# A change to a kernel

A Trainium2 kernel in Tile. Each change is traced through the code before it is run; then its result is given, and at the end why.

## The inputs

From the reference program:

~~~python
D_MODEL = 2048
BATCH = 1
SEQ = 1024
DEPTH = 1
GRID_W = 64
CTX_LEN = 256
N_MOD = 6
ATT_HEADS = 8
ATT_HEAD_DIM = 64
ATT_V_DIM = 2 * ATT_HEAD_DIM
QK_WIDTH = ATT_HEADS * 2 * ATT_HEAD_DIM
ATT_WIDTH = ATT_HEADS * ATT_V_DIM
Q_BLOCK = 128
ROPE_BASE = 10000.0
AXIS_ROT = ATT_HEAD_DIM // 2
POOL_WINDOWS = (2, 4, 8, 16)
POOL_GROUPS = len(POOL_WINDOWS)
POOL_WIDTH = D_MODEL // 4
POOL_GROUP_DIM = POOL_WIDTH // POOL_GROUPS
CONV_WIDTH = D_MODEL // 4
CONV_K = 3
MIX_WIDTH = ATT_WIDTH + POOL_WIDTH + CONV_WIDTH
IN_WIDTH = 2 * QK_WIDTH + ATT_WIDTH + POOL_WIDTH + 3 * CONV_WIDTH
SPLIT_POINTS = (QK_WIDTH, 2 * QK_WIDTH, 2 * QK_WIDTH + ATT_WIDTH,
                2 * QK_WIDTH + ATT_WIDTH + POOL_WIDTH,
                2 * QK_WIDTH + ATT_WIDTH + POOL_WIDTH + CONV_WIDTH,
                2 * QK_WIDTH + ATT_WIDTH + POOL_WIDTH + 2 * CONV_WIDTH)
N_EXPERTS = 16
EXPERT_FF = 1024
CAP_FACTOR = 2
EPS = 1e-6
kernel_name = 'hybrid_parallel_group_dit_block'
def setup_inputs(seed: int = 0) -> dict:
    key = jax.random.key(seed)
    ks = jax.random.split(key, 24)
    nrm = lambda k, s: jax.random.normal(k, s, jnp.float32)
    D, L = D_MODEL, DEPTH
    return {
        'x': nrm(ks[0], (BATCH, SEQ, D)),
        'c': nrm(ks[1], (BATCH, D)),
        'ctx': nrm(ks[2], (BATCH, CTX_LEN, D)),
        'c_ctx': nrm(ks[3], (D,)),
        'w_ada': nrm(ks[4], (L, D, N_MOD * D)) * (0.5 * D ** -0.5),
        'b_ada': nrm(ks[5], (L, N_MOD * D)) * 0.02,
        'norm1_g': 1.0 + 0.02 * nrm(ks[6], (L, D)),
        'norm2_g': 1.0 + 0.02 * nrm(ks[7], (L, D)),
        'w_in': nrm(ks[8], (L, D, IN_WIDTH)) * D ** -0.5,
        'w_out': nrm(ks[9], (L, MIX_WIDTH, D)) * MIX_WIDTH ** -0.5,
        'lambda_q1': 0.1 * nrm(ks[10], (L, ATT_HEAD_DIM)),
        'lambda_k1': 0.1 * nrm(ks[11], (L, ATT_HEAD_DIM)),
        'lambda_q2': 0.1 * nrm(ks[12], (L, ATT_HEAD_DIM)),
        'lambda_k2': 0.1 * nrm(ks[13], (L, ATT_HEAD_DIM)),
        'subln_g': 1.0 + 0.02 * nrm(ks[14], (L, ATT_V_DIM)),
        'pool_w': nrm(ks[15], (L, POOL_GROUPS, POOL_GROUP_DIM, POOL_GROUP_DIM)) * POOL_GROUP_DIM ** -0.5,
        'pool_scale': 1.0 + 0.1 * nrm(ks[16], (L, POOL_WIDTH)),
        'conv_w': nrm(ks[17], (L, CONV_K, CONV_WIDTH)) * CONV_K ** -0.5,
        'w_router': nrm(ks[18], (L, D, N_EXPERTS)) * D ** -0.5,
        'w_gate': nrm(ks[19], (L, N_EXPERTS, D, EXPERT_FF)) * D ** -0.5,
        'w_up': nrm(ks[20], (L, N_EXPERTS, D, EXPERT_FF)) * D ** -0.5,
        'w_down': nrm(ks[21], (L, N_EXPERTS, EXPERT_FF, D)) * EXPERT_FF ** -0.5,
        'final_g': 1.0 + 0.02 * nrm(ks[22], (D,)),
    }
def setup_inputs(seed=0):
    import zlib
    import numpy as np
    out = dict(_drawn_inputs(seed))
    spreads = {}
    factors = {'norm1_g': 6.595,
     'norm2_g': 28.19,
     'lambda_q1': 200.0,
     'lambda_k1': 2.9,
     'lambda_q2': 47.152,
     'lambda_k2': 25.696,
     'subln_g': 174.259,
     'pool_scale': 22.465,
     'final_g': 22.914,
     'ctx': 2.851,
     'c_ctx': 4.211}
    for name, (base, spread) in spreads.items():
        noise = np.random.default_rng([zlib.crc32(name.encode()), seed]).standard_normal(out[name].shape)
        drawn = base * np.exp(spread * noise) if base else spread * noise
        out[name] = __import__('jax').numpy.asarray(drawn.astype(out[name].dtype))
    for name, factor in factors.items():
        out[name] = (out[name] * factor).astype(out[name].dtype)
    return out
~~~

## The kernel

This version passes the check below. Parts that the changes do not touch are left out, as marked.

~~~python
from contextlib import ExitStack
import numpy as np
import concourse.bass as bass
import concourse.tile as tile
from concourse import mybir
from concourse._compat import with_exitstack
F32 = mybir.dt.float32
F32R = mybir.dt.float32r
BF16 = mybir.dt.bfloat16
I32 = mybir.dt.int32
U32 = mybir.dt.uint32
AF = mybir.ActivationFunctionType
ALU = mybir.AluOpType
AX = mybir.AxisListType.X
PSUM = bass.MemoryType.PSUM
DRAM = bass.MemoryType.DRAM
P = 128
D = 2048
KT = D // P
SEQ = 1024
CTX = 256
NKEY = CTX + SEQ
NA = 768
QB = 256
NQB = SEQ // QB
HEADS = 8
NE = 16
CAP = 128
FF = 1024
NFT = FF // P
EPS = 1e-6
POOL_WINDOWS = (2, 4, 8, 16)
OFF_Q, OFF_K, OFF_V, OFF_P, OFF_GB, OFF_GC, OFF_X = 0, 1024, 2048, 3072, 3584, 4096, 4608
LAM_INIT = 0.2
# ... lines 35 to 60 left out
def bcast(ap, n=P):
    return bass.AP(tensor=ap.tensor, offset=ap.offset, ap=[[0, n]] + [list(a) for a in ap.ap])
def raw(ap):
    return ap.bitcast(F32)
class Pools:
    def __init__(self, tc):
        self.tc = tc
        self.open = {}
    def __call__(self, name, bufs=1, side=None, space=None):
        kw = {}
        if side:
            kw["side"] = side
        if space is not None:
            kw["space"] = space
        if space is not DRAM:
            kw["reuse_waits"] = "tile"
        g = self.tc.tile_pool(name=name, bufs=bufs, **kw)
        p = g.__enter__()
        self.open[name] = g
        return p
    def close(self, *names):
        for n in names:
            self.open.pop(n).__exit__(None, None, None)
    def close_all(self):
        for n in list(self.open)[::-1]:
            self.close(n)
def nosync(tc, later, earlier):
    if earlier is not None:
        tc.add_manual_dep(later.ins, earlier.ins.name,
                          mybir.DependencyInfo(mybir.DependencyClass.NoSync, mybir.DependencyReason.DATA),
                          reason="accumulation groups of one bank in order")
def block_kernel(tc, I, out, dbg=None):
# ... lines 93 to 96 left out
    def mm(o, l, r, start=True, stop=True):
        return pe.matmul(o, l, r, start=start, stop=stop, skip_group_check=True)
    dr = mk("dram", space=DRAM)
    kS = [dr.tile([P, 2, NKEY], F32R, name=f"kS{h}") for h in range(HEADS)]
    qS = [dr.tile([P, 2, SEQ], F32R, name=f"qS{h}") for h in range(HEADS)]
    vS = [dr.tile([P, 2, NKEY], F32R, name=f"vS{h}") for h in range(HEADS)]
    pS = [dr.tile([P, SEQ], F32, name=f"pS{g}") for g in range(4)]
    gbS = [dr.tile([P, SEQ], F32, name=f"gbS{g}") for g in range(4)]
    zS = [dr.tile([P, SEQ], F32, name=f"zS{g}") for g in range(4)]
    mixS = [dr.tile([KT, P, QB], F32, name=f"mixS{b}") for b in range(NQB)]
    ssS = [dr.tile([HEADS, QB], F32, name=f"ssS{b}") for b in range(NQB)]
    sclS = [dr.tile([HEADS * 2, P], F32, name=f"sclS{b}") for b in range(NQB)]
    rowS = dr.tile([48, P], F32, name="rowS")
    acc = dr.tile([SEQ, D], F32, name="acc")
    h2S = dr.tile([SEQ, D], F32, name="h2S")
    cp = mk("const", side="left")
    cst = cp.tile([P, 163], F32, name="cst")
# ... lines 114 to 121 left out
    vecs = adump.tile([P, 512], F32, name="vecs", tag="dump")
# ... lines 123 to 133 left out
    colA = cp.tile([P, P], F32, name="colA")
    colB = cp.tile([P, 49], F32, name="colB")
# ... lines 136 to 141 left out
    st = cp.tile([P, KT, 32], F32, name="st")
    neglam = cp.tile([P, 1], F32, name="neglam")
    mods = cp.tile([P, 6, KT], F32, name="mods")
    modc = cp.tile([P, 2, KT], F32, name="modc")
    a_x = cp.tile([P, KT], F32, name="a_x")
    a_c = cp.tile([P, KT], F32, name="a_c")
    s0C = cp.tile([P, NQB, HEADS, 2], F32, name="s0C")
    lsm = cp.tile([P, 8], F32, name="lsm")
    def hc_tile(name):
        return hC.tile([P, 4, QB], F32R, name=name, tag="hc")
    ptr = mk("ptr", bufs=2, side="left", space=PSUM)
    def tr_bank(name, pool=None):
        return (pool or ptr).tile([P, 512], F32, name=name, tag="tr")
# ... lines 155 to 175 left out
    def ada_block(m, j):
        pm = pada.tile([P, 512], F32, name="ada_ps", tag="ada")
        for hb in range(2):
            c0 = m * D + j * 512 + hb * 256
            for u in range(4):
                pool = adap if ada_n[0] % 3 == 0 else ada2[0]
                ada_n[0] += 1
                wt = pool.tile([P, 4, 256], F32, name="ada_w", tag="ada_w")
# ... lines 184 to 187 left out
        sb = adump.tile([P, 512], F32, name="ada_s", tag="dump")
        act.copy(sb, pm)
        pc = pada.tile([P, 512], F32, name="ada_pc", tag="ada")
# ... lines 191 to 193 left out
        ks = slice(4 * j, 4 * j + 4)
# ... lines 195 to 200 left out
    def ada_late(m, j):
        a = adap.tile([P, 1024], F32, name="ada_a", tag="ada_a", bufs=1)
        for k in range(KT):
            wt = adap.tile([P, 1024], F32, name="ada_w", tag="ada_w")
            sp.dma_start(wt, w_ada[k * P:(k + 1) * P, m * D + j * 1024:m * D + (j + 1) * 1024])
            if k == 0:
                dve.tensor_scalar(a, wt, st[:, k, 0:1], None, op0=ALU.mult)
            else:
                dve.scalar_tensor_tensor(a, wt, st[:, k, 0:1], a, op0=ALU.mult, op1=ALU.add)
        pc = pada.tile([P, 512], F32, name="ada_pc", tag="ada")
        for q in range(8):
            mm(pc[:, q:q + 1], a[:, q * P:(q + 1) * P], onec)
        ks = slice(8 * j, 8 * j + 8)
# ... lines 214 to 216 left out
    xcT = xc_pool.tile([P, KT, CTX], F32, name="xcT")
    xT = [ring.tile([P, NA], F32, name=f"xT{k}") for k in range(KT)]
    rst = cp.tile([P, 24], F32, name="rst")
    ssq = cp.tile([P, 48], F32, name="ssq")
    def rms_stats(xt, j, dump):
        n = D // len(dump)
        for i, d in enumerate(dump):
            act.activation(d, xt[:, i * n:(i + 1) * n], AF.Square, accum_out=ssq[:, j + 24 * i:j + 24 * i + 1])
        if len(dump) > 1:
            dve.tensor_tensor(ssq[:, j:j + 1], ssq[:, j:j + 1], ssq[:, j + 24:j + 25], op=ALU.add)
        dve.tensor_scalar(ssq[:, j:j + 1], ssq[:, j:j + 1], 1.0 / D, EPS, op0=ALU.mult, op1=ALU.add)
        gp.tensor_tensor(rst[:, j:j + 1], ssq[:, j:j + 1], mhalf[:, 0:1], op=ALU.pow)
    def norm_tile(pool, src, j, name):
        xt = pool.tile([P, D], F32, name=name, tag="xn")
        sp.dma_start(xt, src)
        dump = [adump.tile([P, D // 2], BF16, name="dump", tag="dump") for _ in range(2)]
        rms_stats(xt, j, dump)
        dve.tensor_scalar(xt, xt, rst[:, j:j + 1], None, op0=ALU.mult)
        return xt
    for i in range(8):
        src = I["x"][0, i * P:(i + 1) * P] if i < 6 else I["ctx"][0, (i - 6) * P:(i - 5) * P]
        xt = norm_tile(xn_pool, src, i, "xt")
        for g in range(4):
            t = pga.tile([P, 512], F32, name="trx", tag="gx1")
# ... lines 241 to 243 left out
            if i < 6:
                for q in range(4):
                    k = 4 * g + q
                    eng = act.copy if q % 2 == 0 else dve.tensor_copy
                    eng(xT[k][:, i * P:(i + 1) * P], t[:, q * P:(q + 1) * P])
            else:
                eng = act.copy if g % 2 == 0 else dve.tensor_copy
                eng(xcT[:, 4 * g:4 * g + 4, (i - 6) * P:(i - 5) * P], t.rearrange("p (k n) -> p k n", n=P))
    mk.close("xn")
# ... lines 253 to 255 left out
    def modulate(j):
        ch, cl = hc_tile(f"hch{j}"), hc_tile(f"hcl{j}")
        hc[j] = (ch, cl)
        for q in range(4):
            k = 4 * j + q
            hi = ring.tile([P, NA], F32R, name=f"hxh{k}")
            lo = ring.tile([P, NA], F32R, name=f"hxl{k}")
# ... lines 263 to 269 left out
    def w_unit(wap, k0, c0, pool, rbufs, sbufs, lo_eng):
        r = pool.tile([P, 8, P], F32, name="w_raw", tag="w_raw", bufs=rbufs)
        sp.dma_start(r, wap[k0 * P:(k0 + 8) * P, c0:c0 + P].rearrange("(k p) n -> p k n", p=P))
        s = pool.tile([P, 2, 8, P], F32R, name="w_split", tag="w_split", bufs=sbufs)
        act.copy(s[:, 0], r)
        lo_eng.tensor_tensor(s[:, 1], r, raw(s[:, 0]), op=ALU.subtract)
        return s
    w_in = I["w_in"][0]
    class ChunkA:
        def __init__(self, off, with_ctx):
            self.off, self.with_ctx = off, with_ctx
            self.x1 = pga.tile([P, 512], F32, name="g_x1", tag="gx1")
            self.x2 = pga.tile([P, 256], F32, name="g_x2", tag="gx2")
            self.c = pga.tile([P, 256], F32, name="g_c", tag="gc", bufs=1) if with_ctx else None
            self.u = {}
# ... lines 285 to 307 left out
    cosA = ev.tile([P, NA], F32, name="cosA")
    sinA = ev.tile([P, NA], F32, name="sinA")
    sp.dma_start(cosA, I["rope"][0, :, 0:NA])
    sp.dma_start(sinA, I["rope"][1, :, 0:NA])
    def hl_store(src, n, scale, dst, pool, bufs):
        p = pool.tile([P, 2, 512], F32R, name="e_hl", tag="e_hl", bufs=bufs)
        act.activation(p[:, 0, :n], src, AF.Copy, scale=scale)
        if scale == 1.0:
            dve.tensor_tensor(p[:, 1, :n], src, raw(p[:, 0, :n]), op=ALU.subtract)
        else:
            dve.scalar_tensor_tensor(p[:, 1, :n], src, scale, raw(p[:, 0, :n]), op0=ALU.mult, op1=ALU.subtract)
        sp.dma_start(raw(dst), raw(p[:, :, :n]))
    def rope_start(ps, n, pool, bufs):
        r = pool.tile([P, 512], F32, name="e_raw", tag="e_raw", bufs=3)
        act.copy(r[:, :n], ps)
        sw = pool.tile([P, 512], F32, name="e_sw", tag="e_sw", bufs=2)
        for b in range(4):
            act.copy(sw[32 * b:32 * b + 32, :n], ps[32 * (b ^ 1):32 * (b ^ 1) + 32])
        return r, sw
    def rope_end(r, sw, n, cos, sin, scale, dst, pool, bufs):
        dve.tensor_tensor(r[:, :n], r[:, :n], cos, op=ALU.mult)
        gp.tensor_tensor(sw[:, :n], sw[:, :n], sin, op=ALU.mult)
        dve.tensor_tensor(r[:, :n], r[:, :n], sw[:, :n], op=ALU.add)
        hl_store(r[:, :n], n, scale, dst, pool, bufs)
    later = []
    def run_later(keep=0):
        while len(later) > keep:
            later.pop(0)()
    def evac_k(h, ps, n, tok0, cos, sin, pool, bufs):
        r, sw = rope_start(ps, n, pool, bufs)
        later.append(lambda: rope_end(r, sw, n, cos, sin, 1.0, kS[h][:, :, CTX + tok0:CTX + tok0 + n], pool, bufs))
    def evac_q(h, ps, n, tok0, cos, sin, pool, bufs):
        r, sw = rope_start(ps, n, pool, bufs)
        later.append(lambda: rope_end(r, sw, n, cos, sin, 0.125, qS[h][:, :, tok0:tok0 + n], pool, bufs))
    def evac_v(h, ps, n, key0, pool, bufs):
        r = pool.tile([P, 512], F32, name="e_raw", tag="e_raw", bufs=3)
        act.copy(r[:, :n], ps)
        t = tr_bank("trV")
        for q in range(n // P):
            pe.transpose(t[:, q * P:(q + 1) * P], r[:, q * P:(q + 1) * P], ident)
        hl_store(t[:, :n], n, 1.0, vS[h][:, :, key0:key0 + n], pool, bufs)
    def evac_plain(ps, n, dst, pool):
        r = pool.tile([P, 512], F32, name="e_raw", tag="e_raw", bufs=3)
        act.copy(r[:, :n], ps)
        sp.dma_start(dst, r[:, :n])
    def finish_k(c, h):
        evac_k(h, c.x1, 512, 0, cosA[:, 0:512], sinA[:, 0:512], ev, 1)
        evac_k(h, c.x2, 256, 512, cosA[:, 512:NA], sinA[:, 512:NA], ev, 1)
        hl_store(c.c, CTX, 1.0, kS[h][:, :, 0:CTX], ev, 1)
    def finish_v(c, h):
        evac_v(h, c.c, CTX, 0, ev, 1)
        evac_v(h, c.x1, 512, CTX, ev, 1)
        evac_v(h, c.x2, 256, CTX + 512, ev, 1)
    def run_chunk(off, with_ctx):
        c = ChunkA(off, with_ctx)
        for k in range(KT):
            c.step(k)
        run_later()
        return c
    ada_left = [(m, j) for m in (2, 3, 4, 5) for j in range(2)]
    def next_ada():
        if ada_left:
            ada_late(*ada_left.pop(0))
# ... lines 371 to 382 left out
    def prep_b():
        for j in range(4):
            hb.append((hc_tile(f"hbh{j}"), hc_tile(f"hbl{j}")))
        for i in range(2):
            xt = xb_pool.tile([P, D], F32, name="xt_b", tag="xn")
            sp.dma_start(xt, I["x"][0, NA + i * P:NA + (i + 1) * P])
            dump = [xb_pool.tile([P, D // 2], BF16, name="dump_b", tag="dump") for _ in range(2)]
# ... lines 390 to 392 left out
            for j in range(4):
# ... lines 394 to 398 left out
                for q in range(4):
# ... lines 400 to 402 left out
                    sc = xb_pool.tile([P, P], F32, name="xb_t", tag="xb_t", bufs=2)
# ... lines 404 to 413 left out
    for g in range(4):
# ... lines 415 to 421 left out
        gcr = ev.tile([P, NA], F32, name="gcr", tag="gcr")
# ... lines 423 to 434 left out
    mrow = ev.tile([48, P], F32, name="mrow")
    act.copy(mrow, t[0:48, 0:P])
    sp.dma_start(rowS, mrow)
    mk.close("xb", "ev", "adap", "wA", "hA", "pga", "pada")
    wB = mk("wB", bufs=1, side="left")
    evB = mk("evB", bufs=1, side="left")
    pgm = mk("pgm", bufs=1, side="left", space=PSUM)
    gm = pgm.tile([P, 512], F32, name="gm")
    psc = mk("psc", bufs=1, side="right", space=PSUM)
    sc = psc.tile([P, 2 * NKEY], F32, name="sc")
    ksp = mk("ksp", bufs=3, side="right")
    vsp = mk("vsp", bufs=1, side="right")
    qsp = mk("qsp", bufs=2, side="right")
    ep = mk("ep", bufs=2, side="right")
    wtp = mk("wtp", bufs=1, side="right")
    wring = wtp.ring(24 * 1024)
    asm = mk("asm", bufs=2, side="right")
    jobs, unit_list, unit_tiles = [], [], {}
    pos = {"job": 0, "unit": 0, "tick": 0, "gen": None, "half": 0}
    due = []
    LOOK = 3
    def add_job(wap, c0, order, parts, finish, start=None, hook=None):
        jobs.append((order, parts, finish, start, hook))
        unit_list.extend((wap, c0, u) for u in order)
    def next_unit():
        i = pos["unit"]
        pos["unit"] += 1
        for j in range(i, min(i + LOOK, len(unit_list))):
            if j not in unit_tiles:
                wap, c0, u = unit_list[j]
                unit_tiles[j] = w_unit(wap, u * 8, c0, wB, 4, 4, gp)
        return unit_tiles.pop(i)
    def gemm256(order, parts, finish, start, hook):
        if start:
            start()
        half = pos["half"]
        pos["half"] = 1 - half
        o = gm[:, half * QB:(half + 1) * QB]
        n = 0
        for u in order:
            s = next_unit()
            for kk in range(8):
                k = u * 8 + kk
                hi, lo = parts()[k // 4]
                for wl, hh in ((0, hi), (0, lo), (1, hi)):
                    mm(o, s[:, wl, kk, :], hh[:, k % 4, :], start=(n == 0), stop=(n == 3 * KT - 1))
                    n += 1
                if hook and kk % 4 == 3:
                    hook()
                yield
        finish(o)
    def run_due(everything=False):
        while due and (everything or due[0][0] <= pos["tick"]):
            due.pop(0)[1]()
    def after(n, f):
        due.append((pos["tick"] + n, f))
        due.sort(key=lambda d: d[0])
    def fill(n):
        for _ in range(n):
            if pos["gen"] is None:
                if pos["job"] == len(jobs):
                    break
                pos["gen"] = gemm256(*jobs[pos["job"]])
                pos["job"] += 1
                next(pos["gen"])
            else:
                try:
                    next(pos["gen"])
                except StopIteration:
                    pos["gen"] = None
            pos["tick"] += 1
            run_due()
    cosB = evB.tile([P, QB], F32, name="cosB")
    sinB = evB.tile([P, QB], F32, name="sinB")
    sp.dma_start(cosB, I["rope"][0, :, NA:SEQ])
    sp.dma_start(sinB, I["rope"][1, :, NA:SEQ])
    class EvB:
        def tile(self, shape, dt, name, tag, bufs):
            return evB.tile([P, 2, QB] if len(shape) == 3 else [P, QB], dt, name=name, tag=tag, bufs=bufs)
    evb = EvB()
    NB = SEQ - NA
    def parts_b():
        return hb
    def b_k(h, ps):
        r, sw = rope_start(ps, NB, evb, 1)
        after(8, lambda: rope_end(r, sw, NB, cosB, sinB, 1.0, kS[h][:, :, CTX + NA:NKEY], evb, 1))
    def b_v(h, ps):
        r = evb.tile([P, 512], F32, name="e_raw", tag="e_raw", bufs=3)
        act.copy(r, ps)
        def rest():
            t = tr_bank("trV")
            for q in range(2):
                pe.transpose(t[:, q * P:(q + 1) * P], r[:, q * P:(q + 1) * P], ident)
            hl_store(t[:, :NB], NB, 1.0, vS[h][:, :, CTX + NA:NKEY], evb, 1)
        after(6, rest)
    def b_q(h, ps):
        r, sw = rope_start(ps, NB, evb, 1)
        after(8, lambda: rope_end(r, sw, NB, cosB, sinB, 0.125, qS[h][:, :, NA:SEQ], evb, 1))
    def b_p(g, ps):
        evac_plain(ps, NB, pS[g][:, NA:SEQ], evb)
    def b_gb(g, ps):
        evac_plain(ps, NB, gbS[g][:, NA:SEQ], evb)
    gcr_b = {}
    def b_gc(g, ps):
        gcr_b[g] = evB.tile([P, QB], F32, name="gcrb", tag="gcrb")
        act.copy(gcr_b[g], ps)
    def b_x(g, ps):
        r = gcr_b.pop(g)
        dve.tensor_tensor(r, r, ps, op=ALU.mult)
        sp.dma_start(zS[g][:, NA:SEQ], r)
        for b in range(NQB):
            for f in (pool_load, conv_load):
                after(16 * b + (6 if f is pool_load else 14), (lambda f=f, b=b: after(12, f(g, b))))
    pw = evB.tile([P, 4, P], F32, name="pw")
    sp.dma_start(pw, I["pool_w"][0].rearrange("g c d -> c g d"))
    HALO = 8
    WP = QB + 2 * HALO
    def pool_load(g, b):
        t0 = b * QB
        x = evB.tile([P, WP], F32, name="pl_x", tag="pl_x", bufs=3)
        a, e = max(t0 - HALO, 0), min(t0 + QB + HALO, SEQ)
        if a > t0 - HALO:
            gp.memset(x[:, 0:HALO], 0.0)
        if e < t0 + QB + HALO:
            gp.memset(x[:, WP - HALO:WP], 0.0)
        sp.dma_start(x[:, a - t0 + HALO:e - t0 + HALO], pS[g][:, a:e])
        cn = evB.tile([P, QB], F32, name="pl_c", tag="pl_c", bufs=3)
        sp.dma_start(cn, bcast(I["inv_cnt"][g, t0:t0 + QB]))
        return lambda: pool_block(g, b, x, cn)
    def pool_block(g, b, x, cn):
        w = POOL_WINDOWS[g]
        y = evB.tile([P, WP], F32, name="pl_y", tag="pl_y", bufs=3)
        gp.tensor_tensor(y[:, 1:WP], x[:, 0:WP - 1], x[:, 1:WP], op=ALU.add)
        lo, hi, sh = 1, WP, 1
        while 2 * sh < w:
            y2 = evB.tile([P, WP], F32, name="pl_y", tag="pl_y", bufs=3)
            gp.tensor_tensor(y2[:, lo + sh:hi - sh], y[:, lo:hi - 2 * sh], y[:, lo + 2 * sh:hi], op=ALU.add)
            lo, hi, sh, y = lo + sh, hi - sh, 2 * sh, y2
        m = y[:, HALO:HALO + QB]
        gp.tensor_tensor(m, m, cn, op=ALU.mult)
        gp.tensor_tensor(m, m, x[:, HALO:HALO + QB], op=ALU.subtract)
        def rest():
            t = tr_bank("trp")
            mm(t[:, 0:QB], pw[:, g], m)
            o = evB.tile([P, QB], F32, name="e_out", tag="e_out", bufs=2)
            act.activation(o, t[:, 0:QB], AF.Copy, scale=psc_col[:, g:g + 1])
            sp.dma_start(mixS[b][8 + g], o)
        after(12, rest)
    def conv_load(g, b):
        t0 = b * QB
        W = QB + 2
        z = evB.tile([P, W], F32, name="cv_z", tag="pl_x", bufs=3)
        a, e = max(t0 - 1, 0), min(t0 + QB + 1, SEQ)
        if a > t0 - 1:
            gp.memset(z[:, 0:1], 0.0)
        if e < t0 + QB + 1:
            gp.memset(z[:, W - 1:W], 0.0)
        sp.dma_start(z[:, a - t0 + 1:e - t0 + 1], zS[g][:, a:e])
        gb = evB.tile([P, QB], F32, name="cv_b", tag="pl_c", bufs=3)
        sp.dma_start(gb, gbS[g][:, t0:t0 + QB])
        return lambda: conv_block(g, b, z, gb)
    def conv_block(g, b, z, gb):
        y = evB.tile([P, QB], F32, name="e_out", tag="e_out", bufs=2)
        act.activation(y, z[:, 0:QB], AF.Copy, scale=cw_col[:, g:g + 1])
        dve.scalar_tensor_tensor(y, z[:, 1:1 + QB], cw_col[:, 4 + g:5 + g], y, op0=ALU.mult, op1=ALU.add)
        dve.scalar_tensor_tensor(y, z[:, 2:2 + QB], cw_col[:, 8 + g:9 + g], y, op0=ALU.mult, op1=ALU.add)
        gp.tensor_tensor(y, y, gb, op=ALU.mult)
        sp.dma_start(mixS[b][12 + g], y)
    CH = (((0, 512), (512, 1024), (1024, 1280)), ((0, 256), (256, 768), (768, 1280)))
    GROUPS = ((0, 4), (4, 8), (8, 10))
    steps = [(h, b, qt) for h in range(HEADS) for b in range(3) for qt in range(2)]
    steps += [(h, 3, qt) for h in range(HEADS) for qt in range(2)]
    NS = len(steps)
    visit = [(h, b == 3) for h, b, qt in steps]
    K_, V_, Q_, E_, W_ = {}, {}, {}, {}, {}
    def load_k(v, m):
        k = ksp.tile([P, 2, NKEY], F32R, name="ks", tag="ks")
        for half in range(2):
            gp.dma_start(k[64 * half:64 * half + 64], kS[v[0]][64 * m:64 * m + 64])
        K_[v, m] = k
    def load_v(v, l):
        t = vsp.tile([P, NKEY // P, P], F32R, name="vh" if l == 0 else "vl", tag=f"v{l}", bufs=2 - l)
        gp.dma_start(t, vS[v[0]][:, l].rearrange("p (k e) -> p k e", e=P))
        V_[v, l] = t
    def load_q(h, b):
        q = qsp.tile([P, 2, QB], F32R, name="qs", tag="qs")
        for l in range(2):
            gp.dma_start(q[64 * l:64 * l + 64], qS[h][:, l, b * QB:(b + 1) * QB].rearrange("(m d) n -> d m n", m=2))
        Q_[h, b] = q
    def score(i, m):
        h, b, qt = steps[i]
        q, k = Q_[h, b], K_[visit[i], m]
        base = m * NKEY
        for c0, c1 in CH[m]:
            o = sc[:, base + c0:base + c1]
            lq = q[:, m, qt * P:(qt + 1) * P]
            mm(o, lq, k[:, 0, c0:c1], stop=False)
            mm(o, lq, k[:, 1, c0:c1], start=False)
        s = sc[:, base:base + NKEY]
        nm = asm.tile([P, 1], F32, name="nm", tag=f"nm{m}")
        dve.tensor_reduce(nm, s, axis=AX, op=ALU.max, negate=True)
        e = ep.tile([P, NKEY], F32, name=f"e{m}", tag=f"e{m}")
        if m == 0:
            ssum = s0C[:, b, h, qt:qt + 1]
        else:
            ssum = asm.tile([P, 1], F32, name="s1", tag="s1")
        act.activation(e, s, AF.Exp, bias=nm, scale=1.0, accum_out=ssum)
        E_[i, m] = (e, ssum)
    def combine(i):
        h, b, qt = steps[i]
        (e0, s0), (e1, s1) = E_[i, 0], E_.pop((i, 1))
        cf = asm.tile([P, 1], F32, name="cf", tag="cf")
        dve.reciprocal(cf, s1)
        dve.tensor_scalar(cf, cf, s0, neglam, op0=ALU.mult, op1=ALU.mult)
        dve.tensor_scalar(cf, cf, 2.0 ** 100, -(2.0 ** 100), op0=ALU.min, op1=ALU.max)
        dve.scalar_tensor_tensor(e0, e1, cf, e0, op0=ALU.mult, op1=ALU.add)
    def turn(i, gi):
        h, b, qt = steps[i]
        if qt == 0 and gi == 0:
            W_[h, b] = [[wring.tile([P, e - a, QB], F32R, name=f"wt{x}") for x in "hl"] for a, e in GROUPS]
        a, e = GROUPS[gi]
        e0 = E_[i, 0][0]
        t = tr_bank("trw")
        for k in range(a, e):
            pe.transpose(t[:, (k - a) * P:(k - a + 1) * P], e0[:, k * P:(k + 1) * P], ident)
        tv = t[:, 0:(e - a) * P].rearrange("p (k n) -> p k n", n=P)
        hi, lo = (w[:, :, qt * P:(qt + 1) * P] for w in W_[h, b][gi])
        act.copy(hi, tv)
        dve.tensor_tensor(lo, tv, raw(hi), op=ALU.subtract)
    def value(i):
        h, b, qt = steps[i]
        wt = W_.pop((h, b))
        vh, vl = V_[visit[i], 0], V_[visit[i], 1]
        o = tr_bank("av")[:, 0:QB]
        n = 0
        for gi, (a, e) in enumerate(GROUPS):
            for k in range(a, e):
                hi, lo = wt[gi][0][:, k - a, :], wt[gi][1][:, k - a, :]
                for vv, ww in ((vh, hi), (vh, lo), (vl, hi)):
                    mm(o, vv[:, k, :], ww, start=(n == 0), stop=(n == 29))
                    n += 1
        at = asm.tile([P, QB], F32, name="at", tag="at")
        act.copy(at, o)
        sp.dma_start(mixS[b][h], at)
        sq = asm.tile([P, QB], F32, name="sq", tag="sq", bufs=1)
        dve.tensor_scalar(sq, at, 2.0 ** -40, 2.0 ** 37, op0=ALU.mult, op1=ALU.min)
        dve.scalar_tensor_tensor(sq, sq, -(2.0 ** 37), sq, op0=ALU.max, op1=ALU.mult)
        def rest():
            t = tr_bank("trs")
            mm(t[0:1, 0:QB], onec, sq)
            row = asm.tile([1, QB], F32, name="ssrow", tag="ssrow", bufs=1)
            dve.tensor_copy(row, t[0:1, 0:QB])
            sp.dma_start(ssS[b][h:h + 1], row)
        after(8, rest)
    pm = {}
    def close_b():
        run_due(True)
        mk.close("evB")
        pm["mxp"] = mk("mxp", bufs=1, side="left")
    w_out = I["w_out"][0]
    mix_parts = {}
    def norm_scales(b):
        sm = pm["mxp"].tile([P, 6, 16], F32, name="nsm", tag="nsm", bufs=1)
        ss, r0, msk, v, rs = (sm[:, i] for i in range(5))
        ss3 = ss.rearrange("p (h q) -> p h q", q=2)
        with nc.allow_non_contiguous_dma(reason="columns of a small table"):
            for qt in range(2):
                sp.dma_start(ss3[:, :, qt], ssS[b][:, qt * P:(qt + 1) * P].rearrange("h p -> p h"))
        dve.reciprocal(r0, s0C[:, b].rearrange("p h q -> p (h q)"))
        dve.tensor_tensor(ss, ss, r0, op=ALU.mult)
        dve.tensor_tensor(ss, ss, r0, op=ALU.mult)
        dve.tensor_scalar(msk, ss, 2.0 ** 48, None, op0=ALU.is_lt)
        dve.tensor_scalar(v, ss, 2.0 ** 47, None, op0=ALU.min)
        dve.tensor_scalar(v, v, 2.0 ** 73, EPS, op0=ALU.mult, op1=ALU.add)
        gp.tensor_tensor(rs, v, mhalf, op=ALU.pow)
        dve.tensor_tensor(rs, rs, msk, op=ALU.mult)
        dve.tensor_tensor(rs, rs, r0, op=ALU.mult)
        t = tr_bank("trn")
        pe.transpose(t[0:16, 0:P], rs, ident)
        row = pm["mxp"].tile([16, P], F32, name="nrow", tag="nrow", bufs=1)
        dve.tensor_copy(row, t[0:16, 0:P])
        sp.dma_start(sclS[b], row)
    def load_scale(b, j):
        bc = pm["mxp"].tile([P, 4, QB], F32, name="nbc", tag="nbc", bufs=1)
        sp.dma_start(bc.rearrange("p h n -> p (h n)"), bcast(sclS[b][8 * j:8 * j + 8].rearrange("a n -> (a n)")))
        return bc
    MIX_ORDER = (2, 3, 0, 1)
    def mix_hook(b):
        seen = []
        def hook():
            j = MIX_ORDER[len(seen)]
            if not seen:
                mix_parts[b] = [None] * 4
            if j == 0:
                norm_scales(b)
            mix_parts[b][j] = split_mix(b, j, load_scale(b, j) if j < 2 else None)
            seen.append(j)
        return hook
    def split_mix(b, j, bc):
        r = pm["mxp"].tile([P, 4, QB], F32, name="mraw", tag="mraw", bufs=1)
        sp.dma_start(r, mixS[b][4 * j:4 * j + 4].rearrange("k p n -> p k n"))
        if bc is not None:
            dve.scalar_tensor_tensor(r, r, sg_col, bc, op0=ALU.mult, op1=ALU.mult)
        hi, lo = hc_tile(f"mxh{b}_{j}"), hc_tile(f"mxl{b}_{j}")
        act.copy(hi, r)
        dve.tensor_tensor(lo, r, raw(hi), op=ALU.subtract)
        return hi, lo
    x1t = {}
    ys = {}
    def out_start(b, f):
        if b == 0 and f == 0:
            close_b()
            hook = mix_hook(0)
            for _ in range(4):
                hook()
        if b == 3 and f == 0:
            x1t[b] = []
            for qt in range(2):
                x1 = pm["ln"].tile([P, D], F32, name="x1", tag="x1q", bufs=2)
                sp.dma_start(x1, I["x"][0, b * QB + qt * P:b * QB + (qt + 1) * P])
                x1t[b].append(x1)
        elif b < 3 and f % 4 == 0:
            for qt in range(2):
                x1 = pm["mxp"].tile([P, 512], F32, name="x1", tag="x1", bufs=4)
                sp.dma_start(x1, I["x"][0, b * QB + qt * P:b * QB + (qt + 1) * P, f * P:(f + 4) * P])
                x1t[b, f // 4, qt] = x1
    def out_finish(b, f, ps):
        y = pm["mxp"].tile([P, QB], F32, name="oy", tag="oy", bufs=4)
        act.activation(y, ps, AF.Copy, scale=mods[:, 2, f:f + 1])
        ys[f % 2] = y
        if f % 2 == 1:
            pair = (ys.pop(0), ys.pop(1))
            after(6, lambda: out_rows(b, f, pair))
    def out_rows(b, f, pair):
        t = tr_bank("tro").rearrange("p (q f n) -> p q f n", q=2, f=2)
        for qt in range(2):
            for i in range(2):
                pe.transpose(t[:, qt, i, :], pair[i][:, qt * P:(qt + 1) * P], ident)
        for qt in range(2):
            x1 = x1t[b][qt] if b == 3 else x1t[b, f // 4, qt]
            fo = f if b == 3 else f % 4
            xs = x1[:, (fo - 1) * P:(fo + 1) * P]
            dve.tensor_tensor(xs, xs, t[:, qt].rearrange("p f n -> p (f n)"), op=ALU.add)
            rows = slice(b * QB + qt * P, b * QB + (qt + 1) * P)
            if b == 3 and f == KT - 1:
                sp.dma_start(acc[rows], x1)
            elif b < 3 and f % 4 == 3:
                sp.dma_start(acc[rows, (f - 3) * P:(f + 1) * P], x1)
    def job_b(f, off, i, hook=None):
        add_job(w_in, off + i * P, (0, 1), parts_b, lambda ps: f(i, ps), hook=hook)
    kv_jobs = [[(b_k, OFF_K, h), (b_v, OFF_V, h)] for h in range(HEADS)]
    pcj = [[(b_p, OFF_P, g), (b_gb, OFF_GB, g), (b_gc, OFF_GC, g), (b_x, OFF_X, g)] for g in range(4)]
    pc = sum(pcj, [])
    qj = [(b_q, OFF_Q, h) for h in range(HEADS)]
    seq = kv_jobs[0] + kv_jobs[1]
    seq += kv_jobs[2] + kv_jobs[3] + qj[0:5]
    seq += kv_jobs[4] + kv_jobs[5] + pc[0:5]
    seq += kv_jobs[6] + kv_jobs[7] + pc[5:10]
    seq += pc[10:16] + qj[5:8]
    for n, (f, off, i) in enumerate(seq):
        job_b(f, off, i)
    for b in range(NQB):
        for f in range(KT):
            add_job(w_out, f * P, (1, 0), (lambda b=b: mix_parts[b]), (lambda ps, b=b, f=f: out_finish(b, f, ps)),
                    start=(lambda b=b, f=f: out_start(b, f)),
                    hook=mix_hook(b + 1) if f == KT - 1 and b < NQB - 1 else None)
    FIRST = 4 * (KT + 1)
    RATE = [12.75] * (48 - 1) + [40.0] * (NS - 47)
    with tc.manual_schedule(engines={pe.engine}):
        fill(FIRST)
        run_due(True)
        load_k(visit[0], 0)
        load_k(visit[0], 1)
        load_v(visit[0], 0)
        load_v(visit[0], 1)
        load_q(*steps[0][:2])
        score(0, 0)
        fill(4)
        score(0, 1)
        fill(4)
        combine(0)
        owed = 0.0
        waiting = None
        for i in range(NS):
            h, b, qt = steps[i]
            owed += RATE[i]
            def part(x):
                global_n = int(owed * x)
                fill(global_n)
                return global_n
            nxt = i + 1 if i + 1 < NS else None
            if i + 2 < NS and steps[i + 2][2] == 0:
                load_q(*steps[i + 2][:2])
            new2 = i + 2 < NS and visit[i + 2] != visit[i + 1]
            if new2:
                load_k(visit[i + 2], 0)
                load_v(visit[i + 2], 0)
            if nxt:
                score(nxt, 0)
                if new2:
                    load_k(visit[i + 2], 1)
            used = part(0.2)
            if waiting is not None:
                value(waiting)
                if visit[waiting] != visit[i]:
                    load_v(visit[i], 1)
                waiting = None
            used += part(0.2)
            if nxt:
                score(nxt, 1)
            used += part(0.2)
            for gi in range(3):
                turn(i, gi)
                used += part(0.13)
            if nxt:
                combine(nxt)
            E_.pop((i, 0))
            if qt == 1:
                waiting = i
            rem = int(owed) - used
            fill(rem)
            owed -= used + rem
        value(waiting)
        run_due(True)
    mk.close("asm", "wtp", "ep", "qsp", "vsp", "ksp", "psc")
    ln = mk("ln", bufs=1, side="right")
    pl = mk("pl", bufs=1, side="right", space=PSUM)
    tk = mk("tk", bufs=1, side="right")
    G2 = ln.tile([P, D], F32, name="G2")
    S2 = ln.tile([P, D], F32, name="S2")
    rowf = rowS.rearrange("(m k) n -> m (k n)", m=3)
    sp.dma_start(S2, bcast(rowf[0]))
    sp.dma_start(G2, bcast(rowf[1]))
    wr = ln.tile([P, KT, 32], F32, name="wr")
    dve.memset(wr, 0.0)
    sp.dma_start(wr[:, :, 0:NE], I["w_router"][0].rearrange("(k p) e -> p k e", p=P))
    affT = tk.tile([NE, SEQ], F32, name="affT")
    def ln2(b, tiles):
        h2T = ln.tile([P, KT, QB], F32, name="h2T", tag="h2T", bufs=1)
        for qt in range(2):
            j = 10 + 2 * b + qt
            rows = slice(b * QB + qt * P, b * QB + (qt + 1) * P)
            if tiles is None:
                x1 = ln.tile([P, D], F32, name="x1r", tag="x1", bufs=2)
                sp.dma_start(x1, acc[rows])
            else:
                x1 = tiles[qt]
            h2 = ln.tile([P, D], F32, name="h2", tag="h2", bufs=2)
            rms_stats(x1, j, [h2])
            dve.scalar_tensor_tensor(h2, x1, rst[:, j:j + 1], G2, op0=ALU.mult, op1=ALU.mult)
            dve.tensor_tensor(h2, h2, S2, op=ALU.add)
            sp.dma_start(h2S[rows], h2)
            for g in range(4):
                t = pl.tile([P, 512], F32, name="trh", tag="tr", bufs=3)
                for q in range(4):
                    k = 4 * g + q
                    pe.transpose(t[:, q * P:(q + 1) * P], h2[:, k * P:(k + 1) * P], ident)
                eng = act.copy if g % 2 == 0 else dve.tensor_copy
                eng(h2T[:, 4 * g:4 * g + 4, qt * P:(qt + 1) * P], t.rearrange("p (k n) -> p k n", n=P))
        rl = pl.tile([P, 512], F32, name="rl", tag="rl", bufs=2)
        for u in range(4):
            for g in range(4):
                mm(rl[32 * g:32 * g + 32, 0:QB], wr[:, 4 * u + g, :], h2T[:, 4 * u + g, :], start=(u == 0), stop=(u == 3))
        lg = ln.tile([P, QB], F32, name="lg", tag="lg", bufs=1)
        act.copy(lg, rl[:, 0:QB])
        for qt in range(2):
            r2 = pl.tile([P, 512], F32, name="rl2", tag="rl", bufs=2)
            mm(r2[:, 0:NE], lg[:, qt * P:(qt + 1) * P], sel16)
            sm = ln.tile([P, 20], F32, name="rsm", tag="rsm", bufs=2)
            dve.tensor_reduce(sm[:, 16:17], r2[:, 0:NE], axis=AX, op=ALU.max, negate=True)
            act.activation(sm[:, 0:NE], r2[:, 0:NE], AF.Exp, bias=sm[:, 16:17], scale=1.0, accum_out=sm[:, 17:18])
            dve.reciprocal(sm[:, 18:19], sm[:, 17:18])
            dve.tensor_scalar(sm[:, 0:NE], sm[:, 0:NE], sm[:, 18:19], None, op0=ALU.mult)
            r3 = pl.tile([P, 512], F32, name="rl3", tag="rl", bufs=2)
            pe.transpose(r3[0:NE, 0:P], sm[:, 0:NE], ident)
            c0 = b * QB + qt * P
            dve.tensor_copy(affT[:, c0:c0 + P], r3[0:NE, 0:P])
    pm["ln"] = ln
    for i, lim in enumerate((68, 102, 102)):
        fill(lim)
        ln2(i, None)
    fill(10 ** 6)
    run_due(True)
    mk.close("mxp", "wB", "hC")
    er = mk("er", bufs=6, side="left")
    es_ = mk("es", bufs=3, side="left")
    ln2(3, x1t[3])
    units = []
    for e in range(NE):
        for k in range(KT // 2):
            units.append((e, "g", k))
            units.append((e, "u", k))
        for half in range(2):
            for k in range(4):
                units.append((e, "d", (half, k)))
    def unit_src(u):
        e, kind, k = u
        if kind == "d":
            half, kk = k
            return I["w_down"][0, e, kk * 256:(kk + 1) * 256, half * 1024:(half + 1) * 1024]
        return I["w_gate" if kind == "g" else "w_up"][0, e, k * 256:(k + 1) * 256, :]
    raws, splits = {}, {}
    PRE = 6
    def fetch(i):
        if i < len(units) and i not in raws:
            r = er.tile([P, 2, 1024], F32, name="er_t", tag="er")
            sp.dma_start(r, unit_src(units[i]).rearrange("(k p) n -> p k n", p=P))
            raws[i] = r
    def split(i):
        if i < len(units) and i not in splits:
            fetch(i)
            r = raws[i]
            s = es_.tile([P, 2, 2, 1024], F32R, name="es_t", tag="es")
            act.copy(s[:, 0], r)
            if i % 3 == 2:
                gp.tensor_tensor(s[:, 1], r, raw(s[:, 0]), op=ALU.subtract)
            else:
                dve.tensor_tensor(s[:, 1], r, raw(s[:, 0]), op=ALU.subtract)
            splits[i] = s
    for i in range(3):
        split(i)
    for i in range(3, 3 + PRE):
        fetch(i)
    work = tk.tile([NE, SEQ], F32, name="work")
    vals = tk.tile([NE, CAP], F32, name="vals")
    idxu = tk.tile([NE, CAP], U32, name="idxu")
    idxf = tk.tile([NE, CAP], F32, name="idxf")
    src = affT
    for r in range(CAP // 8):
        v8 = vals[:, 8 * r:8 * r + 8]
        dve.max(v8, src)
        dve.max_index(idxu[:, 8 * r:8 * r + 8], v8, src)
        if r < CAP // 8 - 1:
            dve.match_replace(work, v8, src, -1.0)
        src = work
    dve.tensor_copy(idxf, idxu)
    gT = cp.tile([P, NE], F32, name="gT")
    idxT = cp.tile([P, NE], I32, name="idxT")
    t = pl.tile([P, 512], F32, name="trk", tag="rl", bufs=2)
    pe.transpose(t[:, 0:NE], idxf, ident[0:NE, 0:NE])
    pe.transpose(t[:, NE:2 * NE], vals, ident[0:NE, 0:NE])
    dve.tensor_copy(idxT, t[:, 0:NE])
    dve.tensor_copy(gT, t[:, NE:2 * NE])
    if "aff" in dbg:
        sp.dma_start(dbg["aff"], affT)
        sp.dma_start(dbg["idx"], idxT)
        sp.dma_start(dbg["gT"], gT)
        sp.dma_start(dbg["mods"], mods)
        sp.dma_start(dbg["neglam"], neglam)
    mk.close("tk", "ln", "pl")
    mk.close("pgm", "ptr")
    ex = mk("ex", bufs=1, side="right")
    pgu = mk("pgu", bufs=1, side="left", space=PSUM)
    pdn = mk("pdn", bufs=1, side="left", space=PSUM)
    pet = mk("pet", bufs=2, side="left", space=PSUM)
    M5 = ex.tile([P, D], F32, name="M5")
    sp.dma_start(M5, bcast(rowf[2]))
    FG = ex.tile([P, D], F32, name="FG")
    sp.dma_start(FG, bcast(I["final_g"]))
    def gather(e):
        xg = ex.tile([P, D], F32, name="xg", tag="xg", bufs=1)
        gp.indirect_dma_start(out=xg, out_offset=None, in_=h2S,
                              in_offset=bass.IndirectOffsetOnAxis(ap=idxT[:, e:e + 1], axis=0))
        return xg
    def transpose_split(x, n, hi, lo):
        for g in range(n // 4):
            t = pet.tile([P, 512], F32, name="tre", tag="tr")
            for q in range(4):
                k = 4 * g + q
                pe.transpose(t[:, q * P:(q + 1) * P], x[:, k * P:(k + 1) * P], ident)
            tv = t.rearrange("p (k n) -> p k n", n=P)
            act.copy(hi[:, 4 * g:4 * g + 4], tv)
            dve.tensor_tensor(lo[:, 4 * g:4 * g + 4], tv, raw(hi[:, 4 * g:4 * g + 4]), op=ALU.subtract)
    def final_rows(x, j, y):
        rms_stats(x, j, [y])
        dve.scalar_tensor_tensor(y, x, rst[:, j:j + 1], FG, op0=ALU.mult, op1=ALU.mult)
    ui = 0
    xg = gather(0)
    for e in range(NE):
        xh = ex.tile([P, KT, P], F32R, name="xh", tag="xh", bufs=1)
        xl = ex.tile([P, KT, P], F32R, name="xl", tag="xl", bufs=1)
        transpose_split(xg, KT, xh, xl)
        if e + 1 < NE:
            xg = gather(e + 1)
        gu = [pgu.tile([P, 1024], F32, name=f"gu{i}", tag=f"gu{i}") for i in range(2)]
        for k2 in range(KT // 2):
            if e == NE - 1 and k2 >= 1:
                for i in range(k2 - 1, KT // 2 - 1 if k2 < KT // 2 - 1 else 8)[:1 if k2 < KT // 2 - 1 else 2]:
                    xf = ex.tile([P, D], F32, name="xf", tag="xf", bufs=2)
                    sp.dma_start(xf, acc[i * P:(i + 1) * P])
                    yf = ex.tile([P, D], F32, name="yf", tag="yf", bufs=2)
# ... lines 1026 to 1039 left out
        hs = ex.tile([P, FF], F32, name="hs", tag="hs", bufs=1)
        act.activation(hs, gu[0], AF.Silu)
        dve.tensor_tensor(hs, hs, gu[1], op=ALU.mult)
        hh = ex.tile([P, NFT, P], F32R, name="hh", tag="hh", bufs=1)
        hl = ex.tile([P, NFT, P], F32R, name="hl", tag="hl", bufs=1)
        transpose_split(hs, NFT, hh, hl)
        y = ex.tile([P, D], F32, name="y", tag="y", bufs=2)
        last = e == NE - 1
        if last:
            xr = ex.tile([P, D], F32, name="xr", tag="xg", bufs=1)
            gp.indirect_dma_start(out=xr, out_offset=None, in_=acc,
                                  in_offset=bass.IndirectOffsetOnAxis(ap=idxT[:, e:e + 1], axis=0))
        for half in range(2):
            dn = pdn.tile([P, 1024], F32, name="dn", tag="dn")
# ... lines 1054 to 1072 left out
        else:
            yo = ex.tile([P, D], F32, name="yo", tag="yf", bufs=2)
# ... lines 1075 to 1087 left out
_INS = ["x", "c", "ctx", "c_ctx", "w_ada", "b_ada", "norm1_g", "norm2_g", "w_in", "w_out", "lambda_q1",
        "lambda_k1", "lambda_q2", "lambda_k2", "subln_g", "pool_w", "pool_scale", "conv_w", "w_router",
        "w_gate", "w_up", "w_down", "final_g"]
def kernel(**inputs):
# ... lines 1092 to 1096 left out
    aps = {n: nc.dram_tensor("in_" + n, a.shape, mybir.dt.from_np(a.dtype), kind="ExternalInput").ap()
           for n, a in arrays.items()}
    out = nc.dram_tensor("out_0", (SEQ, D), F32, kind="ExternalOutput").ap()
# ... lines 1100 to 1104 left out
~~~

## The check

Each version is built for the chip and then run in the instruction-level simulator with its race detector on. The run must end, and the outputs must be finite and agree with the reference within bounds. A version can fail by a data race, a semaphore race, a deadlock, NaN or inf, wrong values, a read of memory that it has not written, or a refusal by the build. The simulator fills memory that was never written with NaN and refuses most reads of bytes that still belong to an earlier tile. Tile gives a tile its slot at its first write; tiles of one tag take their slots in the order in which the code first writes them, while other ready work may be reordered; a deadlock over slots is found when the kernel is built.

## Change 1, to the kernel above

~~~diff
--- before.py
+++ after.py
@@ -600,7 +600,7 @@
         dve.scalar_tensor_tensor(y, z[:, 2:2 + QB], cw_col[:, 8 + g:9 + g], y, op0=ALU.mult, op1=ALU.add)
         gp.tensor_tensor(y, y, gb, op=ALU.mult)
         sp.dma_start(mixS[b][12 + g], y)
-    CH = (((0, 512), (512, 1024), (1024, 1280)), ((0, 256), (256, 768), (768, 1280)))
+    CH = (((0, 512), (512, 1024), (1024, 1280)), ((256, 768), (768, 1280), (0, 256)))
     GROUPS = ((0, 4), (4, 8), (8, 10))
     steps = [(h, b, qt) for h in range(HEADS) for b in range(3) for qt in range(2)]
     steps += [(h, 3, qt) for h in range(HEADS) for qt in range(2)]
@@ -799,7 +799,7 @@
                     start=(lambda b=b, f=f: out_start(b, f)),
                     hook=mix_hook(b + 1) if f == KT - 1 and b < NQB - 1 else None)
     FIRST = 4 * (KT + 1)
-    RATE = [12.75] * (48 - 1) + [40.0] * (NS - 47)
+    RATE = [8.5 if i % 2 == 0 else 17.0 for i in range(47)] + [35.0 if i % 2 == 0 else 45.0 for i in range(NS - 47)]
     with tc.manual_schedule(engines={pe.engine}):
         fill(FIRST)
         run_due(True)
@@ -833,19 +833,20 @@
                 score(nxt, 0)
                 if new2:
                     load_k(visit[i + 2], 1)
-            used = part(0.2)
+            used = part(0.15)
+            turn(i, 0)
+            used += part(0.2)
+            turn(i, 1)
+            used += part(0.2)
             if waiting is not None:
                 value(waiting)
                 if visit[waiting] != visit[i]:
                     load_v(visit[i], 1)
                 waiting = None
-            used += part(0.2)
             if nxt:
                 score(nxt, 1)
             used += part(0.2)
-            for gi in range(3):
-                turn(i, gi)
-                used += part(0.13)
+            turn(i, 2)
             if nxt:
                 combine(nxt)
             E_.pop((i, 0))
~~~

### Trace

**Step 1. The diff, hunk by hunk.**
- `CH`: the three column ranges of map m=1 are reordered to (256,768), (768,1280), (0,256). It touches `sc` (PSUM) and slices of `k`.
- `RATE`: constants become alternating values, 8.5/17.0 then 35.0/45.0. It touches how many GEMM ticks `fill` issues per step.
- Loop body: `turn(i, 0)` and `turn(i, 1)` move ahead of `value(waiting)`; `turn(i, 2)` comes after `score(nxt, 1)`; the `part` fractions change. It touches tag "tr" of `ptr` (2 PSUM banks), `wring` (24 * 1024), `asm`, and `load_v(visit[i], 1)`.

**Step 2. The score ranges.** `base = m * NKEY` is 1280 for m=1, and a bank holds 512 fp32.
- (256,768) becomes 1536..2048, which is bank 3.
- (768,1280) becomes 2048..2560, which is bank 4.
- (0,256) becomes 1280..1536, the upper half of bank 2.

Each range stays inside one bank and the union is unchanged. Question: does the start in bank 2 harm the m=0 part at 1024..1280? The Trainium skill says a starting matmul clears the written-bits of its whole bank in the written quadrants, not the data. Every group is two adjacent matmuls, `mm(o, lq, k[:, 0, c0:c1], stop=False)` then `mm(o, lq, k[:, 1, c0:c1], start=False)`. PE is under `tc.manual_schedule(engines={pe.engine})`, so no other group of bank 2 is open between them. The m=0 group is complete before m=1 begins. The `k` slices stay within 0..1280. The reordering is sound.

**Step 3. The rates.** There are 8*3*2 = 48 steps plus 16, so NS = 64.
- The first list has 47 entries. An even/odd pair gives 25.5, equal to 2*12.75.
- The second list has 17 entries, 9*35 + 8*45 = 675 against 680.

Question: is a K or V block read before the job that writes it has been issued? One job takes 16 yields plus the StopIteration, so 17 ticks; `FIRST` = 68 covers heads 0 and 1. `load_k` for head h runs at i = 6h-2, an even index, so whole pairs precede it.
- Head 2, i=10: 127 ticks plus the 8 early ones, against 34 needed for its two jobs.
- Head 4, i=22: 280 ticks, against 11 jobs, 187.
- Head 7, i=40: 510 ticks, against 22 jobs (9 + 9 + 4), 374.

The `after(8, ...)` callbacks fit in the margins. Query jobs 5 to 7 are last in the 36 jobs, 612 ticks. `load_q(5, 3)` is issued at i=56, after roughly 595 + 9*40 ticks. Nothing is read early on account of the rates.

**Step 4. Bytes of the weight ring.** `wring = wtp.ring(24 * 1024)`. The first `turn` of a query block creates `wring.tile([P, e - a, QB], F32R, ...)` for "hl" over `GROUPS` (0,4), (4,8), (8,10).
- Group 0: 4*256*4 = 4096 bytes each for hi and lo, 8192.
- Group 1: 8192.
- Group 2: 2048 each, 4096.

One block takes 20480 bytes per partition. Is the ring size in bytes or in elements? As fp32 elements it would be 96 KiB. Printed pools live beside it are `wB` at 4*4 + 4*8 = 48 KiB, `ksp` 30 KiB, `vsp` 15 KiB, `ep` 20 KiB, `qsp` 4 KiB, and eight `hb` tiles of 4 KiB, 32 KiB. That is 149 KiB, and 96 more exceeds the roughly 208 KiB the Trainium skill gives as usable. So the size is bytes: 24576, one block of 20480 plus 4096 over.

**Step 5. Hand run of i=0 and i=1.** At i=0, (h,b,qt) = (0,0,0) and `waiting` is None. `turn(0, 0)` creates the six tiles in an empty ring, and the turns write their left halves. At i=1, qt=1, no tiles are created; the turns write the right halves. Each `turn` takes a "tr" bank, releases it after `act.copy(hi, tv)` and the subtraction into `lo`, and nothing blocks. At the end `waiting = i` gives waiting=1.

**Step 6. Hand run of i=2.** steps[2] = (0,1,0), qt=0. The issue order is now:
1. `turn(2, 0)`: creates six new tiles; four transposes into bank t0; `act.copy(hi, tv)`; `dve.tensor_tensor(lo, tv, raw(hi), ...)`.
2. some `fill` ticks.
3. `turn(2, 1)`: transposes into bank t1, then hi and lo of group 1.
4. some `fill` ticks.
5. `value(1)`: `o = tr_bank("av")[:, 0:QB]`, then 30 matmuls reading the old six tiles.

The old six tiles are still live, because their last readers are the matmuls in item 5. The free ring space is 4096 bytes, enough for the new group-0 hi. The new group-0 lo needs 4096 more: 20480 + 8192 = 28672 > 24576. So the `lo` subtraction must wait for an old tile to be released, that is, for matmuls of `value(1)`.

**Step 7. Can `value(1)` start without that subtraction?** Its output "av" is a tile of tag "tr" in `ptr`, `mk("ptr", bufs=2, ...)`: two slots.
- t0 is held until `lo` of group 0 has read it, and that subtraction is blocked on the ring.
- t1 is held until hi and lo of group 1 are written, and their ring tiles also follow the blocked one.
- "av" is the third tile and needs t0 or t1 released.

Any "tr" bank taken by a callback in the `fill` between `turn(2, 1)` and `value(1)` only meets the shortage earlier. The cycle is: `lo` waits for ring space, the space waits for the matmuls of `value(1)`, the matmuls wait for a "tr" slot, and the slot waits for `lo`.

**Step 8. Could reordering break the cycle?** PE is scheduled manually in code order, so `value(1)` cannot move ahead of the transposes of `turn(2, 1)`. Tiles of one tag also get their slots in the order of the first writes in the code, so "av" cannot take a slot before t0 and t1. Previously `value(waiting)` stood before the turns, and its reads let the old ring tiles go. No later instruction frees ring bytes of block (0,0), since `value` is their only reader.

**Step 9. Remaining places.** `turn(i, 2)` still precedes `E_.pop((i, 0))`, so the e0 entry exists. `combine(nxt)` still follows `score(nxt, 1)`. `load_v(visit[i], 1)` still follows the `value` that reads the old "vl". None adds another fault. The omitted lines, `step` and `ada_late` among them, do not bear on this cycle.

**Step 10. Weighing.** The score order and the rates are harmless. The cycle at i=2 is certain on every schedule, since it rests on byte totals, two PSUM slots and a fixed PE order. It is a slot deadlock, which should be found as the kernel is built, before any value is computed. The forecast is a deadlock.

Verdict before the run: it deadlocks (chance of passing: 3 in 100).

### Result

The version deadlocked.

~~~text
DeadlockException: Deadlock detected!
Tile qs_8589 (needed by I-8590, InstDMACopy from kernel.py::622) is waiting for a slot of tag 'qs' (without tag= or offset=, a tile's tag is its name) of pool 'qsp' (bufs=2); all of that tag's slots are held by qs_8138, qs_8338.
Tile ks_8607 (needed by I-8608, InstDMACopy from kernel.py::613) is waiting for a slot of tag 'ks' (without tag= or offset=, a tile's tag is its name) of pool 'ksp' (bufs=3); all of that tag's slots are held by ks_8070, ks_8073, ks_8592.
Tile vl_8922 (needed by I-8923, InstDMACopy from kernel.py::617) is waiting for a slot of tag 'v1' of pool 'vsp' (bufs=1); all of that tag's slots are held by vl_8078.
Tile pl_c_11398 (needed by I-11399, InstDMACopy from kernel.py::562) is waiting for a slot of tag 'pl_c' (without tag= or offset=, a tile's tag is its name) of pool 'evB' (bufs=3); all of that tag's slots are held by cv_b_11171, cv_b_11323, pl_c_11249.
Tile w_split_8545 (needed by I-8546, InstTensorCopy from kernel.py::274) is waiting for a slot of tag 'w_split' (without tag= or offset=, a tile's tag is its name) of pool 'wB' (bufs=4); all of that tag's slots are held by w_split_8240, w_split_8301, w_split_8368, w_split_8479.
Tile wtl_8354 (needed by I-8365, InstTensorTensor from kernel.py::663) is waiting for a slot of tag 'ring_7770_7' of pool 'wtp' (bufs=1); live tiles on the bytes of that tag's free slots: wth_8159.
Tile wth_8355 (needed by I-8379, InstTensorCopy from kernel.py::662) is waiting for a slot of tag 'ring_7770_8' of pool 'wtp' (bufs=1); live tiles on the bytes of that tag's free slots: wtl_8160.
Tile av_8384 (needed by I-8385, InstMatmult from kernel.py::98) is waiting for a slot of tag 'tr' of pool 'ptr' (bufs=2); all of that tag's slots are held by trw_8359, trw_8374.
[cut]
~~~

## Trying a fix

Steps 6 and 7 found this: `wtl_8354` is the `lo` of group 0 waiting on bytes of `wth_8159`, and `av_8384` finds `tr` held by `trw_8359` and `trw_8374`. Moving `turn(i, 1)` ahead of `value(waiting)` takes the second bank; a repair must leave that bank for "av".

~~~diff
--- before.py
+++ after.py
@@ -837,6 +837,4 @@
             turn(i, 0)
             used += part(0.2)
-            turn(i, 1)
-            used += part(0.2)
             if waiting is not None:
                 value(waiting)
@@ -844,4 +842,6 @@
                     load_v(visit[i], 1)
                 waiting = None
+            turn(i, 1)
+            used += part(0.2)
             if nxt:
                 score(nxt, 1)
~~~

With one bank held by `turn(i, 0)`, "av" gets the other; its matmuls free the old ring tiles, and the waiting `lo` then goes through. The ring stays at 24576 bytes, so no SBUF is added. The risk is a callback in the `fill` between, which has only one `tr` bank; each printed one takes and returns a single bank without needing `value`. Left-out lines and the alternating rates keep a little doubt. Chance of passing: 88 in 100.

The patched version passed the check.

The patched version passed, so the deadlock is gone; it was not run on a chip. The patch cures the fault and keeps `turn(i, 0)` ahead of `value(waiting)`, but gives up that lead for `turn(i, 1)`. "must leave that bank" is too strong: ring bytes for the blocked tiles would also break the cycle. "without needing `value`" is false: `mm(t[0:1, 0:QB], onec, sq)` reads an earlier call's `sq`, issued before the turn.

## Why change 1 failed

The rule comes from the code's sizes and order: tiles written ahead of the consumer that frees their ring bytes may wait for it only while that consumer can still get its own slot. PE keeps code order under `tc.manual_schedule`, so reordering cannot break the cycle. Before the change `value(waiting)` stood ahead of every turn, so the old block's last readers were already issued. The qs, ks, vl, pl_c and w_split waits are likely knock-on.

On a chip. The build stops while the instructions are being ordered, so no program exists and nothing reaches a chip.

On a chip. The build stops while the instructions are being ordered, so no program exists and nothing reaches a chip.

The trace in hindsight. The forecast of a deadlock was right, and step 7 decided it.

Step 8 is false in "`value` is their only reader": `dve.tensor_tensor(lo, tv, raw(hi), op=ALU.subtract)` also reads the hi tiles, though earlier, so the cycle stands.

Step 4's doubt over bytes or elements is settled: the eighth ring tile already finds no room. Steps 2 and 3 are supported too, since the patched version keeps the new `CH` and `RATE`, though neither was run alone. The named left-out lines were not relied on.

To carry over. When a change moves the consumer of a ring's old tiles behind the writers of the next tiles, add up the ring's bytes for both blocks, and, where the consumer's own output takes a slot of the tag that those writers use, count whether the blocked writers leave it one.
